# A change to a kernel

A Trainium2 kernel in raw Bass. Each change is traced through the code before it is run; then its result is given, and at the end why.

## The inputs

From the reference program:

~~~python
D_MODEL = 2048
BATCH = 1
SEQ = 256
DEPTH = 2
GRID_W = 64
A_HEAD_DIM = 128
A_WIDTH = D_MODEL // 2
A_HEADS = A_WIDTH // A_HEAD_DIM
HGRN_CHUNK = 64
B_WIDTH = D_MODEL // 2
B_GROUP_DIM = 128
B_GROUPS = B_WIDTH // B_GROUP_DIM
B_CHUNK = 128
IN0_COLS = 5 * A_WIDTH + 2 * B_WIDTH
MIX0_WIDTH = A_WIDTH + B_WIDTH
C_HEAD_DIM = 128
C_Q_HEADS = D_MODEL // C_HEAD_DIM
C_KV_HEADS = C_Q_HEADS // 4
C_GROUP = C_Q_HEADS // C_KV_HEADS
C_Q_BLOCK = 128
ROPE_THETA = 10000.0
IN1_COLS = (C_Q_HEADS + 2 * C_KV_HEADS) * C_HEAD_DIM
MIX1_WIDTH = C_Q_HEADS * C_HEAD_DIM
D_FF = 5632
CONV_W = 3
N_EVEN = (DEPTH + 1) // 2
N_ODD = DEPTH // 2
ALPHA = (2.0 * DEPTH) ** 0.25
BETA = (8.0 * DEPTH) ** -0.25
LN_EPS = 1e-5
RMS_EPS = 1e-6
DEPTH_2 = 1
D_RNN = 2048
RNN_BLOCKS = 16
RNN_BLOCK_W = D_RNN // RNN_BLOCKS
CONV_W_2 = 4
LRU_C = 8.0
HEAD_DIM = 128
HEADS_PER_GROUP = 8
DILATED_GROUPS = ((128, 1), (512, 4), (2048, 16))
N_GROUPS = len(DILATED_GROUPS)
ATTN_BLOCK = 128
def setup_inputs(seed=0):
    out = dict(first_inputs(seed))
    for name, value in second_inputs(seed + 1).items():
        if name != "x":
            out[name + "_2"] = value
    return out
def setup_inputs(seed=0):
    import zlib
    import numpy as np
    out = dict(_drawn_inputs(seed))
    spreads = {}
    factors = {'hgrn_lb_table': 4.589,
     'hgrn_norm_g': 8.0,
     'gmlp_ln_g': 8.0,
     'gmlp_ln_b': 8.0,
     'gmlp_bias': 8.0,
     'q_norm_g': 8.0,
     'k_norm_g': 8.0,
     'ffn_conv_b': 3.836,
     'b_rg_2': 8.0,
     'b_ig_2': 8.0,
     'ln_post_g_2': 3.938}
    for name, (base, spread) in spreads.items():
        noise = np.random.default_rng([zlib.crc32(name.encode()), seed]).standard_normal(out[name].shape)
        drawn = base * np.exp(spread * noise) if base else spread * noise
        out[name] = __import__('jax').numpy.asarray(drawn.astype(out[name].dtype))
    for name, factor in factors.items():
        out[name] = (out[name] * factor).astype(out[name].dtype)
    return out
~~~

## The kernel

This version passes the check below. Parts that the changes do not touch are left out, as marked.

~~~python
import math
from contextlib import ExitStack
import numpy as np
import concourse.bass as bass
from concourse import mybir
from concourse.alu_op_type import AluOpType as ALU
F32 = mybir.dt.float32
F32R = mybir.dt.float32r
I32 = mybir.dt.int32
ACT = mybir.ActivationFunctionType
AX = mybir.AxisListType.X
P = 128
T = 256
DM = 2048
MT = DM // P
# ... lines 16 to 18 left out
HT = 1024 // P
CK, CF = 4, 4
CHUNK = CK * CF * P
NRAW, NHI = 4, 3
ALPHA = (2.0 * 2) ** 0.25
LN_EPS, RMS_EPS = 1e-5, 1e-6
SEG = 64
NSEG = T // SEG
LRU_C = 8.0
WINDOWS = ((128, 1), (512, 4), (2048, 16))
STAGES = [("mix0_in", 14, 4), ("mix0_out", 4, 4),
          ("up0", 2 * FG, 4), ("down0", 4, FT // CK),
          ("attn_in", 6, 4), ("attn_out", 4, 4),
          ("up1", 2 * FG, 4), ("down1", 4, FT // CK),
          ("rnn_in", 8, 4), ("half0", 10, 4), ("half1", 10, 4), ("gates", 8, 4),
          ("dil_out", 4, 2), ("rnn_out", 4, 4), ("last_out", 4, 4)]
TASK0, CHUNK0, NTASK, NCHUNK_OF = {}, {}, {}, {}
_t = _c = 0
for _name, _n, _k in STAGES:
    TASK0[_name], CHUNK0[_name], NTASK[_name], NCHUNK_OF[_name] = _t, _c, _n, _k
    _t += _n
# ... lines 40 to 51 stand in the diff
BLOCK0 = {n: 4 * i for i, n in enumerate(BY_TOKEN)}
FEEDS = {"mix0_out": ("up0", 0), "down0": ("attn_in", 1), "attn_out": ("up1", 2), "down1": ("rnn_in", 3)}
FED_BY = {nxt: (name, occ) for name, (nxt, occ) in FEEDS.items()}
PARS = [("hgrn_lb_table", 3 * HT), ("hgrn_norm_g", HT),
        ("qk_norm_g", (16 + 4) // 2),
        ("ffn_conv_w", 2 * 3 * 2 * FT), ("ffn_conv_b", 2 * 2 * FT),
        ("conv_w_2", 4 * MT), ("conv_b_2", MT), ("b_rg_2", MT), ("b_ig_2", MT),
        ("lru_lambda_2", MT)]
PAR0, _c = {}, 0
for _name, _n in PARS:
    PAR0[_name] = _c
    _c += _n
NPAR = _c
ROWS = ["ln1_g0", "ln1_b0", "ln2_g0", "ln2_b0", "ln1_g1", "ln1_b1", "ln2_g1", "ln2_b1", "ln_pre", "ln_post"]
CONS = [("ident", P), ("seg_start", T), ("fw_mask", 4 * P), ("bw_mask", 4 * P),
        ("rope1_cos", T), ("rope1_sin", T),
# ... lines 68 to 70 left out
for _name, _n in CONS:
    CON0[_name] = _c
    _c += _n
NCON = _c
def program(nc, d):
    ctx = ExitStack()
    with ctx:
# ... lines 78 to 86 left out
        raw = place("w_raw", [P, NRAW, CHUNK])
        wlo = place("w_lo", [P, NRAW, CHUNK], F32R, raw0)
        whi = place("w_hi", [P, NHI, CHUNK], F32R)
        X0 = at[0]
        xhl = place("x_hi_lo", [P, MT, 2 * T], F32R)
        z = place("resid", [P, 2, DM])
# ... lines 93 to 99 left out
        ident = place("ident", [P, P])
# ... lines 101 to 103 left out
        nrg = place("rnn_cols", [P, 4 * MT])
# ... lines 105 to 116 left out
        acc = ctx.enter_context(nc.psum_tensor("acc", [P, 8, 2 * T], F32))
# ... lines 118 to 121 left out
        (row_g, row_b), end = over(W0, [[P, DM], [P, DM]])
        assert end <= W0 + WSIZE
        stats = small[:, 0:48].rearrange("p (b q s) -> p b q s", b=2, q=4)
        moments = small[:, 48:52].rearrange("p (b m) -> p b m", b=2)
        std, rst = small[:, 52:54], small[:, 54:56]
        parts = small[:, 56:64].rearrange("p (b q) -> p b q", b=2)
        warm, shift = small[:, 64:65], small[:, 66:68]
        (pre_row, u_tok), end = over(U0 + 4 * 56 * T, [[P, DM], [P, 2, DM]])
        assert end <= U0 + 4 * 80 * T
        (pre_squares,), _ = over(U0, [[P, 2, DM]])
        (last_squares,), _ = over(U0 + 4 * 32 * T, [[P, 2, DM]])
        (y_tok,), _ = over(U0 + 4 * 48 * T, [[P, 2, DM]])
        (post_row,), _ = over(U0 + 4 * 80 * T, [[P, DM]])
        def sem(name):
            return ctx.enter_context(nc.semaphore(name))
        raw_landed = [sem("raw_landed%d" % j) for j in range(NRAW)]
# ... lines 138 to 143 left out
        acc_free = sem("acc_free")
        moving_ready = sem("moving_ready")
# ... lines 146 to 151 left out
        x_hi = sem("x_hi")
# ... lines 153 to 157 left out
        ln_var = sem("ln_var")
        ln_std = sem("ln_std")
        ln_shift = sem("ln_shift")
        tok_norm = sem("tok_norm")
        x_tok = sem("x_tok")
        turned = sem("turned")
        z_norm = sem("z_norm")
        squares = sem("squares")
        out_ready = sem("out_ready")
# ... lines 167 to 177 left out
        def cast_chunk(act, n):
            act.wait_ge(raw_landed[n % NRAW], 16 * (n // NRAW + 1))
            if n >= NHI:
                act.wait_ge(chunk_used, n - NHI + 1)
            act.activation(whi[:, n % NHI, :], raw[:, n % NRAW, :], ACT.Copy).then_inc(weights_hi, 1)
        def split_chunk(dve, n):
            dve.wait_ge(weights_hi, n + 1)
            dve.tensor_tensor(wlo[:, n % NRAW, :], raw[:, n % NRAW, :], whi[:, n % NHI, :].bitcast(F32),
                              ALU.subtract).then_inc(weights_split, 1)
        def half_of(n, h):
            at0 = h * (CHUNK // 2)
            return [w[:, n % depth, at0:at0 + CHUNK // 2] for w, depth in ((raw, NRAW), (whi, NHI), (wlo, NRAW))]
        def cast_halves(act, n):
            for h, landed, done in ((0, half_landed[n], half_hi), (1, raw_landed[n], weights_hi)):
                src, hi, _ = half_of(n, h)
                act.wait_ge(landed, 16)
                act.activation(hi, src, ACT.Copy).then_inc(done, 1)
        def split_halves(dve, n):
            for h, landed, done in ((0, half_hi, half_split), (1, weights_hi, weights_split)):
                src, hi, lo = half_of(n, h)
                dve.wait_ge(landed, n + 1)
                dve.tensor_tensor(lo, src, hi.bitcast(F32), ALU.subtract).then_inc(done, 1)
        def drive(eng, name, piece, after_task, between=None, hold=False):
            per, nch = 2, NCHUNK_OF[name]
            evicts = eng is nc.vector
            for i in range(NTASK[name] // 2):
                for t in range(per):
                    for c in range(1, nch):
                        n = CHUNK0[name] + i * (per * nch) + t * nch + c
                        if between:
                            between(i, t, c)
                        last = t == 1 and i == NTASK[name] // 2 - 1
                        if not (last and hold and c == nch - 1) and n + 2 < NCHUNKS:
                            piece(eng, n + 2)
                        if c == nch - 1:
                            if (last or evicts) and after_task:
                                after_task(i, t, TASK0[name] + i * per + t, n)
                            if not (last and hold) and n + 3 < NCHUNKS:
                                piece(eng, n + 3)
                            if not (last or evicts) and after_task:
                                after_task(i, t, TASK0[name] + i * per + t, n)
        def multiply(pe, name, moving, ready=None, extra=None, banks_read=None, before_k=None, by_token=()):
            per, nch = 2, NCHUNK_OF[name]
            for i in range(NTASK[name] // 2):
                for t in range(per):
                    pe.wait_ge(acc_free, TASK0[name] + i * per + t + 1)
                    if banks_read:
                        banks_read(i, t)
                    for c in range(nch):
                        n = CHUNK0[name] + i * (per * nch) + t * nch + c
                        if extra:
                            extra(i, t, c)
                        if t == 0 and ready:
                            ready(pe, c)
                        pe.wait_ge(half_split if n < 2 else weights_split, n + 1)
                        if isinstance(i, int) and (i, t) in by_token:
                            token_chunk(c, n, 4 * t, nch).then_inc(chunk_used, 1)
                            continue
                        if n < 2:
                            places = [(2 * h + f, kk) for h in range(2) for kk in range(CK) for f in range(2)]
                        elif c < nch - 1:
                            places = [(f, kk) for kk in range(CK) for f in range(CF)]
# ... lines 240 to 258 stand in the diff
                                nc.tensor.matmul(*rest, start=False, stop=False)
                                last = nc.tensor.matmul(*both, start=False,
                                                        stop=(k == CK * nch - 1))
                        last.then_inc(chunk_used, 1)
        def token_chunk(c, n, bank0, nch):
            for kk in range(CK):
                k = CK * c + kk
                at0 = kk * CF * P
                hi, lo = whi[:, n % NHI, at0:at0 + CF * P], wlo[:, n % NRAW, at0:at0 + CF * P]
                for b in range(2):
                    dst = acc[:, bank0 + b, :]
                    x_hi_b, x_lo_b = (xhl[:, k, x0 + b * P:x0 + (b + 1) * P] for x0 in (0, T))
                    nc.tensor.matmul(dst, x_hi_b, hi, start=(k == 0), stop=False)
                    nc.tensor.matmul(dst, x_hi_b, lo, start=False, stop=False)
                    last = nc.tensor.matmul(dst, x_lo_b, hi, start=False, stop=(k == CK * nch - 1))
            return last
        def multiply_by_token(pe, name, moving, ready=None, banks_read=None):
            per, nch = 2, NCHUNK_OF[name]
            for i in range(NTASK[name] // 2):
                for t in range(per):
                    pe.wait_ge(acc_free, TASK0[name] + i * per + t + 1)
# ... lines 280 to 286 stand in the diff
                        pe.wait_ge(weights_split, n + 1)
                        if c < nch - 1:
                            places = [(b, kk) for kk in range(CK) for b in range(2)]
                        else:
                            places = [(b, kk) for b in range(2) for kk in range(CK)]
                        for b, kk in places:
                            o = token_products(moving, n, b, 4 * t + b, kk, CK * c + kk, nch)
# ... lines 294 to 300 stand in the diff
                                for kk in range(CK):
                                    o = token_products(moving, n, b, 4 * t + b, kk, CK * c + kk, nch)
                                if b == 1:
                                    o.then_inc(chunk_used, 1)
        def token_products(moving, n, b, bank, kk, k, nch):
            at0 = kk * CF * P
            w_hi, w_lo = whi[:, n % NHI, at0:at0 + CF * P], wlo[:, n % NRAW, at0:at0 + CF * P]
            x_hi_b, x_lo_b = (moving(k, x0 + b * P, x0 + (b + 1) * P) for x0 in (0, T))
            nc.tensor.matmul(acc[:, bank, :], x_hi_b, w_hi, start=(k == 0), stop=False)
            nc.tensor.matmul(acc[:, bank, :], x_hi_b, w_lo, start=False, stop=False)
            o = nc.tensor.matmul(acc[:, bank, :], x_lo_b, w_hi, start=False, stop=(k == CK * nch - 1))
            if k == CK * nch - 1 and b == 0:
                o.then_inc(block_done, 1)
            return o
        def x_moving(k, a, b):
            return xhl[:, k, a:b]
        def hid_moving(k, a, b):
            return hid[:, k, a:b]
        def ready_from(name):
            def ready(pe, c):
                pe.wait_ge(moving_ready, READY0[name] + c + 1)
# ... lines 322 to 324 left out
        def read_out(dst, bank):
            return nc.vector.tensor_reduce(dst, halves(bank), AX, ALU.add)
        def dve_store(first_tile):
            def after(i, t, task, n):
                nc.vector.wait_ge(chunk_used, n + 1)
                for f in range(CF):
                    o = read_out(u[:, bass.ds(first_tile + i * 8 + t * 4 + f, 1), :].squeeze(1), 4 * t + f)
                o.then_inc(acc_free, 1)
# ... lines 333 to 338 left out
        def lo_part(dve, q, src, count, dst=None):
            dst = xhl[:, 4 * q:4 * q + 4, :] if dst is None else dst
            dve.wait_ge(x_hi, count)
            nc.vector.tensor_tensor(dst[:, :, T:2 * T], src, dst[:, :, 0:T].bitcast(F32), ALU.subtract)\
                .then_inc(moving_ready, 1)
        def hi_part(act, q, src, dst=None):
            dst = xhl[:, 4 * q:4 * q + 4, :] if dst is None else dst
            nc.scalar.activation(dst[:, :, 0:T], src, ACT.Copy).then_inc(x_hi, 1)
        def wait_block(eng, name, q, b, n):
            if b == 0:
                eng.wait_ge(block_done, BLOCK0[name] + q + 1)
            else:
                eng.wait_ge(chunk_used, n + 1)
        def part(b, at0, n):
            return z[:, b, at0:at0 + n]
        def affine(dve, b, at0, n):
            zp = part(b, at0, n)
            dve.scalar_tensor_tensor(zp, zp, moments[:, b, 0:1], row_g[:, at0:at0 + n], ALU.subtract, ALU.mult)
            dve.drain()
            return dve.scalar_tensor_tensor(zp, zp, rst[:, b:b + 1], row_b[:, at0:at0 + n], ALU.mult, ALU.add)
        def group_cols(g):
            return GROUPS[g][0] * P, GROUPS[g][1] * P
        def group_affine(dve, nxt, g, b):
            at0, n = group_cols(g)
# ... lines 363 to 373 stand in the diff
            if b:
                o.then_inc(x_tok, 1)
        def group_norm(act, occ, g, b):
            zp = part(b, *group_cols(g))
            act.wait_ge(ln_shift, 2 * occ + b + 1)
            act.activation(zp, zp, ACT.Identity, bias=shift[:, b:b + 1], scale=rst[:, b:b + 1]).then_inc(tok_norm, 1)
        def dve_rstd(dve, count, b, n=1):
            dve.wait_ge(ln_std, count)
            dve.reciprocal(rst[:, b:b + n], std[:, b:b + n])
            dve.drain()
        def dve_shift(dve, b):
            dve.scalar_tensor_tensor(shift[:, b:b + 1], moments[:, b, 0:1], -1.0, rst[:, b:b + 1],
                                     ALU.mult, ALU.mult).then_inc(ln_shift, 1)
        def dve_store_half(hf):
            by_feature = dve_store(dil_tile(0, 0) if hf == 0 else None)
            def after(i, t, task, n):
# ... lines 390 to 394 left out
                first = dil_tile(hf, 2 * i + t)
                if (i, t) in V_BY_TOKEN:
                    for b in range(2):
                        o = dve.tensor_copy(flat(tiles(first + 2 * b, 2)), acc[:, 4 * t + b, :])
                else:
                    for f in range(CF):
                        o = read_out(u[:, first + f, :], 4 * t + f)
                o.then_inc(acc_free, 1)
            return after
        def dve_residual(name):
            occ = FEEDS[name][1]
            def after(i, t, task, n):
                dve, q = nc.vector, 2 * i + t
                if name == "mix0_out" and q == 0:
                    dve.wait_ge(z_landed, 16)
                for b in range(2):
                    zp = part(b, 512 * q, 512)
                    wait_block(dve, name, q, b, n)
                    o = dve.scalar_tensor_tensor(zp, zp, ALPHA, acc[:, 4 * t + b, :], ALU.mult, ALU.add)
                    if b:
                        o.then_inc(acc_free, 1)
                    dve.drain()
                    dve.bn_stats(stats[:, b, q, :], zp)
                    if q == 3:
                        dve.drain()
                        dve.bn_aggr(moments[:, b, :], stats[:, b].rearrange("p q s -> p (q s)")).then_inc(ln_var, 1)
                        if b == 0:
                            dve.wait_ge(rows_landed, 16 * (2 * occ + 2))
                        dve_rstd(dve, 2 * occ + b + 1, b)
# ... lines 424 to 444 stand in the diff
            pe.wait_ge(x_tok, NGROUP * FED_BY[nxt][1] + g + 1)
            for k in range(k0, k0 + n):
# ... lines 447 to 464 stand in the diff
                dve.wait_ge(pre_landed, 16)
# ... lines 466 to 484 stand in the diff
            def root(b):
                act.wait_ge(ln_var, 2 * occ + b + 1)
                act.activation(std[:, b:b + 1], moments[:, b, 1:2], ACT.Sqrt, bias=eps[:, 0:1]).then_inc(ln_std, 1)
            root(0)
            cast_chunk(act, CHUNK0[nxt] + 1)
            root(1)
            if name == "down1":
                for b in range(2):
                    for q in range(4):
                        act.wait_ge(z_norm, 4 * b + q + 1)
                        act.activation(pre_squares[:, b, 512 * q:512 * q + 512], part(b, 512 * q, 512), ACT.Square,
                                       accum_out=parts[:, b, q:q + 1]).then_inc(squares, 1)
                act.wait_ge(ln_var, 9)
# ... lines 498 to 520 stand in the diff
                        for dst, cn, n in ((cos1, "rope1_cos", T), (sin1, "rope1_sin", T)):
                            nc.scalar.dma_start(dst[:], d["con"][:, CON0[cn]:CON0[cn] + n]).then_inc(at_["con"], 16)
                if between:
                    between(i, t, c)
            return run
        def first_dve(name, between):
# ... lines 527 to 537 stand in the diff
                        for pad in (gpad, vpad):
                            dve.memset(pad[:, :, 0:1], 0.0)
                            dve.memset(pad[:, :, T + 1:T + 2], 0.0)
                        dve.drain()
                between(i, t, c)
            return run
        def load_row(act, dst, row, landed):
            act.dma_start(dst, d["rows"][row:row + 1, :].partition_broadcast(P)).then_inc(landed, 16)
        def tail_act(name):
            occ = FEEDS[name][1]
            def run(i, t, c):
                act = nc.scalar
                if (i, t, c) == (0, 1, 1):
                    if name.startswith("down"):
                        act.wait_ge(hid_ready, (int(name[4]) + 1) * FG + 1)
                    load_row(act, row_g[:], 2 * occ, rows_landed)
                    load_row(act, row_b[:], 2 * occ + 1, rows_landed)
                if name == "down1" and (i, t, c) == (1, 1, 9):
# ... lines 556 to 564 left out
        def conv(layer, pad, out, i, val, tiles):
# ... lines 566 to 568 left out
            def c(first, f):
                return par[:, bass.ds(first + i * 4 + f, 1)]
            for f in tiles:
                dve.tensor_scalar(out[:, f, :], pad[:, f, 1:T + 1], c(w0 + 2 * FT, f), c(b0, f),
                                  ALU.mult, ALU.add)
            for j in (0, 2):
                dve.drain()
                for f in tiles:
                    o = dve.scalar_tensor_tensor(out[:, f, :], pad[:, f, j:j + T], c(w0 + j * 2 * FT, f),
                                                 out[:, f, :], ALU.mult, ALU.add)
            return o
        def dve_pad(i, t, task, n):
            nc.vector.wait_ge(chunk_used, n + 1)
            for f in range(CF):
                o = read_out((vpad if t else gpad)[:, f, 1:T + 1], 4 * t + f)
            o.then_inc(acc_free, 1)
# ... lines 585 to 611 left out
        def pool_hidden(layer):
            pool = nc.gpsimd
            for i in loop(pool, FG):
# ... lines 615 to 620 left out
                pool.tensor_tensor(hid[:, bass.ds(i * 4, 4), T:2 * T], vconv[:],
                                   hid[:, bass.ds(i * 4, 4), 0:T].bitcast(F32), ALU.subtract)\
# ... lines 623 to 631 left out
        assert end <= X0 + 4 * MT * 2 * T
# ... lines 633 to 652 left out
        def utile(first, n, i):
            return u[:, bass.ds(i * n + first, n), :]
        def tiles(first, n=4):
            return u[:, first:first + n, :]
# ... lines 657 to 662 left out
        def hgrn_in_act(i, t, c):
# ... lines 664 to 669 left out
            if c == 1 and 0 <= j < 4:
                act.wait_ge(acc_free, j + 3)
                act.activation(tiles(F0 + 4 * j), tiles(F0 + 4 * j), ACT.Sigmoid).then_inc(hg["sig"], 1)
            if c == 1 and task == 2:
                for dst, row in ((gm_row_g, "gmlp_ln_g"), (gm_row_b, "gmlp_ln_b")):
                    act.dma_start(dst[:], d[row].partition_broadcast(P)).then_inc(gm["rows"], 16)
            if c == 2 and task == 6:
                act.wait_ge(gm["var"], 1)
                act.activation(std, moments[:, :, 1], ACT.Sqrt, bias=eps[:, 0:1]).then_inc(gm["std"], 1)
            if c == 2 and 0 <= task - 3 < 4:
                k = task - 3
                act.wait_ge(hg["ktok_ps"], k + 1)
                for b in range(2):
                    o = act.activation(flat(tiles(L0 + 4 * k + 2 * b, 2)), acc[:, b0 + b, :], ACT.Copy)
# ... lines 684 to 698 left out
            if c == 1 and GT0 <= j < GT0 + 2:
                act.wait_ge(acc_free, j + 3)
# ... lines 701 to 784 left out
        def dve_store_in(i, t, task, n):
# ... lines 786 to 793 left out
            o.then_inc(acc_free, 1)
# ... lines 795 to 813 left out
        def hgrn_in_pe(i, t, c):
            pe, task, b0 = nc.tensor, 2 * i + t, 4 * (1 - t)
            k = task - 3
            if c == 2 and 0 <= k < 4:
                pe.wait_ge(acc_free, task + 2)
# ... lines 819 to 827 left out
            if c == 1 and task == 11:
                pe.wait_ge(acc_free, task + 2)
                pe.wait_ge(gm["con"], 32)
                pe.wait_ge(gm["norm"], 1)
                for m in range(HT):
                    for n in range(2):
                        dst = acc[:, b0 + m // 2, (m % 2) * T + n * P:(m % 2) * T + (n + 1) * P]
# ... lines 835 to 850 left out
        def hgrn_act(act):
            act.wait_ge(acc_free, TASK0["mix0_out"] + 2)
# ... lines 853 to 921 left out
                lo_part(dve, q, tiles(UU0 - 8 + 4 * q), READY0["mix0_out"] + q - 1)
# ... lines 923 to 931 left out
            lo_part(dve, 0, tiles(Q0), READY0["mix0_out"] + 3)
# ... lines 933 to 936 left out
        def hgrn_pool(pool):
            hgrn_in_pool(pool)
            pool.wait_ge(chunk_used, CHUNK0["mix0_out"])
# ... lines 940 to 946 left out
        def hgrn_pe(pe):
# ... lines 948 to 964 left out
            pe.wait_ge(acc_free, TASK0["mix0_out"] + 2)
# ... lines 966 to 1021 left out
        def norm_turn_act(i, t, c):
# ... lines 1023 to 1025 left out
            if c == 1:
                act.wait_ge(acc_free, TASK0["attn_in"] + j + 3)
# ... lines 1028 to 1043 left out
        def norm_turn_dve(i, t, c):
# ... lines 1045 to 1051 left out
            elif c == 3:
# ... lines 1053 to 1061 left out
                dve.tensor_tensor(four, four, r_rn[:], ALU.mult).then_inc(at_["turned"], 1)
        def norm_turn_pe(i, t, c):
# ... lines 1064 to 1067 left out
            pe.wait_ge(acc_free, TASK0["attn_in"] + j + 3)
# ... lines 1069 to 1076 left out
        def attn_act(act):
            act.wait_ge(acc_free, TASK0["attn_out"] + 2)
# ... lines 1079 to 1082 left out
            for n in range(NUNIT + 1):
# ... lines 1084 to 1092 left out
                if n:
# ... lines 1094 to 1099 left out
                    act.activation(xhl[:, 2 * m:2 * m + 2, 0:T],
                                   acc[:, 6 + m % 2, :].rearrange("p (h n) -> p h n", h=2), ACT.Copy)\
                       .then_inc(x_hi if m % 2 else at_["hi"], 1)
        def attn_dve(dve):
            for n in range(NUNIT + 2):
# ... lines 1105 to 1122 left out
                if n >= 2:
                    m = n - 2
                    if m % 2:
                        dve.wait_ge(x_hi, READY0["attn_out"] + m // 2 + 1)
                    else:
                        dve.wait_ge(at_["hi"], m // 2 + 1)
                    dst = xhl[:, 2 * m:2 * m + 2, :]
                    o = dve.tensor_tensor(dst[:, :, T:2 * T], acc[:, 6 + m % 2, :].rearrange("p (h n) -> p h n", h=2),
                                          dst[:, :, 0:T].bitcast(F32), ALU.subtract)
                    o.then_inc(moving_ready if m % 2 else at_["lo"], 1)
# ... lines 1133 to 1137 left out
        def attn_pe(pe):
# ... lines 1139 to 1145 left out
            pe.wait_ge(acc_free, TASK0["attn_out"] + 1)
            pe.wait_ge(at_["turned"], NTURN)
            scores(0)
            scores(1)
            pe.wait_ge(acc_free, TASK0["attn_out"] + 2)
# ... lines 1151 to 1155 left out
            for n in range(NUNIT):
# ... lines 1157 to 1167 left out
                if n >= 2:
                    if n % 2:
                        pe.wait_ge(moving_ready, READY0["attn_out"] + n // 2)
# ... lines 1171 to 1177 left out
            pe.wait_ge(moving_ready, READY0["attn_out"] + 4)
# ... lines 1179 to 1184 left out
        def rnn_act(i, t, c):
            act, task = nc.scalar, 2 * i + t
            if c == 1 and task == 0:
                act.wait_ge(ru["abs"], 1)
                act.activation(nrg[:, TMP:TMP + MT], nrg[:, TMP:TMP + MT], ACT.Exp, scale=-1.0).then_inc(ru["e"], 1)
# ... lines 1190 to 1212 left out
            if c == 2 and task == 5:
                for dst, cn, n in ((cos2[:], "rope2_cos", T), (sin2[:], "rope2_sin", T), (mask0[:], "dil_mask0", 3 * P),
                                   (mask1[:], "dil_mask1", 3 * T)):
                    act.dma_start(dst, d["con"][:, CON0[cn]:CON0[cn] + n]).then_inc(dl["con"], 16)
            q = task - 5
            if c == 2 and 0 <= q < 4:
                act.wait_ge(acc_free, TASK0["rnn_in"] + 4 + q + 3)
# ... lines 1220 to 1249 left out
        def rnn_dve(i, t, c):
# ... lines 1251 to 1275 left out
            if c == 3 and 0 <= q < 4:
# ... lines 1277 to 1282 left out
                dve.scalar_tensor_tensor(xq, xq, 1.0, four(R0, q), ALU.add, ALU.mult).then_inc(ru["bsq"], 1)
# ... lines 1284 to 1295 left out
        def rnn_pe(i, t, c):
            pe, q = nc.tensor, 2 * i + t - 2
            if c == 1 and 0 <= q < 4:
                if q == 0:
                    pe.wait_ge(ru["con"], 16)
                pe.wait_ge(acc_free, TASK0["rnn_in"] + q + 4)
# ... lines 1302 to 1332 left out
        dl = {n: sem("dl_" + n) for n in ("con", "swap", "cos", "turned", "score_ps", "max", "exp", "prob",
# ... lines 1334 to 1353 left out
        def dil_dve(hf, i, t, c):
# ... lines 1355 to 1359 left out
            if c == 1 and w < 4:
# ... lines 1361 to 1370 left out
                dve.tensor_reduce(dmx[:, 1:2], dp1[:], AX, ALU.max)
# ... lines 1372 to 1383 left out
        def dil_pe(hf):
            def extra(i, t, c):
                pe, w, bank = nc.tensor, 2 * i + t, 4 * (1 - t)
                n = 4 * hf + w
                if c == 1 and w <= 4:
                    pe.wait_ge(acc_free, TASK0[DIL_DURING[hf]] + w + 2)
# ... lines 1390 to 1398 left out
                if c == 1 and w < 4:
                    if w == 0:
                        pe.wait_ge(dl["turned"], 6 * hf + 6)
# ... lines 1402 to 1407 left out
                if c == 3 and w < 4:
                    pe.wait_ge(dl["prob"], n + 1)
                    for g in range(3):
                        nc.tensor.transpose(acc[:, bank, g * P:(g + 1) * P], dp0[:, g * P:(g + 1) * P], ident[:])
                    for x in range(6):
                        o = nc.tensor.transpose(acc[:, bank + 1 + x // 4, (x % 4) * P:(x % 4 + 1) * P],
                                                dp1[:, x * P:(x + 1) * P], ident[:])
# ... lines 1415 to 1424 left out
        def dil_pool(hf):
            def run(pool):
                pool.wait_ge(dl["con"], 64)
                def cos(j):
                    pool.wait_ge(acc_free, j + (TASK0["half%d" % hf] + 3))
                    if hf or not isinstance(j, int):
                        pool.wait_ge(dl["turned"], j + 6 * hf)
# ... lines 1432 to 1445 left out
        def turn_act(hf):
            def between(i, t, c):
# ... lines 1448 to 1450 left out
                act.wait_ge(acc_free, j + (TASK0["half%d" % hf] + 3))
                if hf or not isinstance(j, int) or j:
                    act.wait_ge(dl["turned"], j + 6 * hf)
# ... lines 1454 to 1457 left out
        def turn_dve(hf):
            def between(i, t, c):
# ... lines 1460 to 1467 left out
                dve.tensor_tensor(turn_tiles(hf, j), t_rot[0:ROT], t_cos[0:ROT], ALU.add)\
                   .then_inc(dl["turned"], 1)
# ... lines 1470 to 1472 left out
        DX, GR, GA = 12, 3 * MT, 4 * MT
        def four_hidden(first):
            return hid[:, first:first + 4, :]
        def gates_act(i, t, c):
            act, task = nc.scalar, 2 * i + t
            if c == 1 and task >= 1:
                act.wait_ge(acc_free, TASK0["gates"] + task + 2)
# ... lines 1480 to 1485 left out
        def gates_dve(i, t, c):
            task = 2 * i + t
            if c == 3 and task in (5, 6):
                lo_part(nc.vector, 0, tiles(OD + 4 * (task - 5)), READY0["dil_out"] + task - 4,
                        four_hidden(DX + 4 * (task - 5)))
            dil_dve(1, i, t, c)
        def rnn_split_act(i, t, c):
            if i == 0:
                if t == 0:
                    nc.scalar.wait_ge(chunk_used, CHUNK0["dil_out"])
                for q in (2 * t, 2 * t + 1):
                    hi_part(nc.scalar, q, tiles(UX0 + 4 * q))
        def rnn_split_dve(i, t, c):
            if i == 0:
                for q in (2 * t, 2 * t + 1):
                    lo_part(nc.vector, q, tiles(UX0 + 4 * q), READY0["rnn_out"] + q + 1)
        def dve_gated(which):
            def after(i, t, task, n):
# ... lines 1504 to 1507 left out
                for f in range(CF):
                    o = read_out(etmp[:, f, :], 4 * t + f)
                o.then_inc(acc_free, 1)
                dve.drain()
                first, own = tiles(GA + 4 * q), tiles((GR if which else GA) + 4 * q)
                o = dve.tensor_tensor(own, own, etmp[:], ALU.mult)
                if which:
                    dve.drain()
                    dve.tensor_tensor(own, first, own, ALU.add).then_inc(merged, 1)
# ... lines 1517 to 1522 left out
        def merge_dve(i, t, c):
            q = 2 * i + t - 1
            if c == 2 and q >= 0:
                lo_part(nc.vector, q, tiles(GR + 4 * q), READY0["last_out"] + q + 1, four_hidden(4 * q))
        def act_last(i, t, task, n):
            act, q = nc.scalar, 2 * i + t
            for b in range(2):
                wait_block(act, "last_out", q, b, n)
                act.activation(last_squares[:, b, 512 * q:512 * q + 512], acc[:, 4 * t + b, :], ACT.Square,
                               accum_out=parts[:, b, q:q + 1])\
                   .then_inc(squares, 1)
                if q == 3:
                    act.wait_ge(ln_var, 10 + b)
                    act.activation(std[:, b:b + 1], moments[:, b, 0:1], ACT.Sqrt, bias=eps[:, 1:2], scale=1.0 / DM)\
                       .then_inc(ln_std, 1)
        def dve_last(i, t, task, n):
            dve, q = nc.vector, 2 * i + t
# ... lines 1540 to 1562 stand in the diff
            wd = d["weights"]
            for q in range(NRAW):
                sp.dma_start(tiles(L0 + 4 * q), d["x"][:, 4 * q:4 * q + 4, :]).then_inc(x_landed[q], 16)
                if q < 2:
                    for h, landed in enumerate((half_landed[q], raw_landed[q])):
                        sp.dma_start(half_of(q, h)[0], wd[q][:, h * (CHUNK // 2):(h + 1) * (CHUNK // 2)]).then_inc(landed, 16)
                else:
                    sp.dma_start(raw[:, q, :], wd[q]).then_inc(raw_landed[q], 16)
            sp.dma_start(par[:], d["par"]).then_inc(par_landed, 16)
            for dst, cn, n in ((ident[:], "ident", P), (seg1[:], "seg_start", T), (flat(fwm[:]), "fw_mask", 4 * P)):
                sp.dma_start(dst, d["con"][:, CON0[cn]:CON0[cn] + n]).then_inc(con_landed, 16)
            with sp.Fori(1, NCHUNKS // NRAW) as i:
                for s in range(NRAW):
                    sp.wait_ge(chunk_used, i * NRAW + s - (NRAW - 1))
                    sp.dma_start(raw[:, s, :], wd[bass.ds(i * NRAW + s, 1)].squeeze(0)).then_inc(raw_landed[s], 16)
            for b in range(2):
                for q in range(4):
                    sp.wait_ge(out_ready, 4 * b + q + 1)
                    sp.dma_start(d["out"][:, b, 512 * q:512 * q + 512], part(b, 512 * q, 512)).then_inc(out_stored, 16)
            sp.wait_ge(out_stored, 128)
        @block.gpsimd
        def _(pool):
            for name in on:
                if name.startswith("up"):
                    pool_hidden(int(name[2]))
                elif name == "mix0_in":
                    hgrn_pool(pool)
                elif name == "attn_in":
# ... lines 1591 to 1594 left out
        def _(act):
# ... lines 1596 to 1602 left out
            for name in on:
                if name in FEEDS:
                    tail = tail_act(name)
                    def tail_between(i, t, c):
                        if name == "mix0_out" and (i, t, c) == (0, 0, 1):
# ... lines 1608 to 1617 left out
                elif name == "dil_out":
                    drive(act, name, cast_chunk, None, between=rnn_split_act)
                    load_row(act, post_row[:], 9, post_landed)
                elif name == "rnn_out":
                    drive(act, name, cast_chunk, None, between=merge_act)
                    merge_act(2, 0, 1)
                elif name == "last_out":
                    drive(act, name, cast_chunk, act_last)
                elif name == "mix0_in":
                    drive(act, name, cast_chunk, None, between=hgrn_in_act)
                elif name == "attn_in":
                    drive(act, name, cast_chunk, None, between=first_act(name, norm_turn_act))
                elif name == "rnn_in":
# ... lines 1631 to 1641 left out
                if name == "mix0_in":
                    hgrn_act(act)
                elif name == "attn_in":
                    attn_act(act)
                elif name == "rnn_in":
                    rnn_act(4, 0, 2)
        @block.vector
        def _(dve):
            dve.memset(ones[:], 1.0)
            dve.memset(eps[:, 0:1], LN_EPS)
            dve.memset(eps[:, 1:2], RMS_EPS).then_inc(acc_free, 2)
# ... lines 1653 to 1659 left out
            for name in on:
                if name in FEEDS:
                    def residual_between(i, t, c):
# ... lines 1663 to 1665 left out
                        if name == "mix0_out" and (i, t, c) == (0, 0, 1):
                            lo_part(dve, 1, tiles(Q0 + 4), READY0[name] + 4)
# ... lines 1668 to 1675 left out
                elif name == "dil_out":
                    drive(dve, name, split_chunk, dve_gated(0), between=rnn_split_dve)
                elif name == "rnn_out":
                    drive(dve, name, split_chunk, dve_gated(1), between=merge_dve)
                    merge_dve(2, 0, 2)
                elif name == "last_out":
                    drive(dve, name, split_chunk, dve_last)
                elif name == "mix0_in":
                    drive(dve, name, split_chunk, dve_store_in, between=hgrn_in_dve)
                elif name == "attn_in":
                    drive(dve, name, split_chunk, dve_store(FIRST_TILE[name]), between=first_dve(name, norm_turn_dve))
                elif name == "rnn_in":
# ... lines 1688 to 1698 left out
                if name == "mix0_in":
                    hgrn_dve(dve)
                elif name == "attn_in":
                    attn_dve(dve)
                elif name == "rnn_in":
# ... lines 1704 to 1706 left out
        def _(pe):
            for name in on:
                if name in ("down0", "down1"):
                    multiply_by_token(pe, name, hid_moving, hid_from(int(name[4])))
                elif name == "dil_out":
                    multiply(pe, name, lambda k, a, b: hid[:, DX + k, a:b], ready_from(name))
                elif name == "last_out":
                    multiply_by_token(pe, name, hid_moving, ready_from(name))
                elif name == "mix0_out":
                    multiply_by_token(pe, name, lambda k, a, b: xhl[:, (k + HT) % MT, a:b], ready_from(name),
                                      hgrn_read)
                elif name == "attn_out":
# ... lines 1719 to 1725 left out
                elif name == "attn_in":
                    multiply(pe, name, x_moving, None, norm_turn_pe, norm_turn_read, turn_before(pe, name))
                elif name == "rnn_in":
                    multiply(pe, name, x_moving, None, rnn_pe, rnn_read, turn_before(pe, name))
                elif name == "mix0_in":
# ... lines 1731 to 1741 left out
def constants():
# ... lines 1743 to 1758 left out
    first = p % half < n2
# ... lines 1760 to 1763 left out
    first = p < rot // 2
# ... lines 1765 to 1778 left out
def kernel(**inputs):
# ... lines 1780 to 1788 left out
    first = [2, 3, 4, 5, 12, 13, 6, 7, 10, 11, 0, 1, 8, 9]
    w_in_ab, w_in_ab_rows = tasks(a["w_in_ab"][0]), tasks_by_row(a["w_in_ab"][0])
    parts = [w_in_ab[first[:4]], w_in_ab_rows[first[4:8]], w_in_ab[first[8:]], tasks_by_row(np.roll(a["w_out_ab"][0], -HT * P, 0)), tasks(a["ffn_up"][0], pairs), tasks_by_row(a["ffn_down"][0]),
# ... lines 1792 to 1822 left out
~~~

## The check

Each version is built for the chip and then run in the instruction-level simulator with its race detector on. The run must end, and the outputs must be finite and agree with the reference within bounds. A version can fail by a data race, a semaphore race, a deadlock, NaN or inf, wrong values, a read of memory that it has not written, or a refusal by the build. The simulator fills memory that was never written with NaN and refuses most reads of bytes that still belong to an earlier tile.

## Change 1, to the kernel above

~~~diff
--- before.py
+++ after.py
@@ -40,12 +40,14 @@
     _c += _n * _k
 NCHUNKS = _c
 assert NCHUNKS % NRAW == 0
-GROUPS = [(0, 2), (2, 2), (4, 4), (8, 4), (12, 4)]
-NGROUP, NPAIR = len(GROUPS), MT // 2
-TURN_BEFORE = {1: 1, 3: 2, 6: 3, 10: 4}
+GROUPS = [(0, 1), (1, 1), (2, 2), (4, 4), (8, 4), (12, 4)]
+PIECES = [(0, 1), (1, 1)] + [(k, 2) for k in range(2, MT, 2)]
+NGROUP, NPIECE = len(GROUPS), len(PIECES)
+PIECE_AT = {k: j for j, (k, _n) in enumerate(PIECES)}
+TURN_BEFORE = {1: 2, 3: 3, 6: 4, 10: 5}
 READY0, _t = {}, 0
-for _name, _n in (("mix0_in", 4), ("mix0_out", 4), ("up0", NPAIR), ("attn_in", NPAIR), ("attn_out", 4),
-                  ("up1", NPAIR), ("rnn_in", NPAIR), ("dil_out", 2), ("rnn_out", 4), ("last_out", 4)):
+for _name, _n in (("mix0_in", 4), ("mix0_out", 4), ("up0", NPIECE), ("attn_in", NPIECE), ("attn_out", 4),
+                  ("up1", NPIECE), ("rnn_in", NPIECE), ("dil_out", 2), ("rnn_out", 4), ("last_out", 4)):
     READY0[_name] = _t
     _t += _n
 BY_TOKEN = ("mix0_out", "down0", "attn_out", "down1", "last_out")
@@ -240,19 +242,27 @@
                         else:
                             places = [(f, kk) for f in range(CF) for kk in range(CK)]
                         first = before_k and isinstance(i, int) and (i, t) == (0, 0)
+                        if first and c == 0:
+                            before_k(0)
+                            for f in range(CF):
+                                pe.matmul(acc[:, 4 * t + f, 0:T], wlo[:, n % NRAW, f * CK * P:f * CK * P + P],
+                                          moving(0, 0, T), start=True, stop=False)
+                            before_k(0, 1)
                         if first and c == nch - 1:
                             for kk in range(CK):
                                 before_k(CK * c + kk)
                         for f, kk in places:
                             bank, k = 4 * t + f, CK * c + kk
-                            if first and c < nch - 1 and f == 0:
+                            if first and c < nch - 1 and f == 0 and k:
                                 before_k(k)
                             if n < 2 and (f, kk) == (2, 0):
                                 pe.wait_ge(weights_split, n + 1)
                             w0 = (f * CK + kk) * P
                             both = (acc[:, bank, :], whi[:, n % NHI, w0:w0 + P], moving(k, 0, 2 * T))
                             rest = (acc[:, bank, 0:T], wlo[:, n % NRAW, w0:w0 + P], moving(k, 0, T))
-                            if k == 0:
+                            if k == 0 and first:
+                                last = nc.tensor.matmul(*both, start=False, stop=False, skip_group_check=True)
+                            elif k == 0:
                                 nc.tensor.matmul(*both, start=True, stop=False)
                                 last = nc.tensor.matmul(*rest, start=False, stop=False)
                             else:
@@ -280,7 +290,8 @@
                     if banks_read:
                         banks_read(i, t)
                     last = t == 1 and i == NTASK[name] // 2 - 1
-                    for c in range(nch - 2 if last else nch):
+                    held = (3 if name == "down1" else 2) if last else 0
+                    for c in range(nch - held):
                         n = CHUNK0[name] + i * (per * nch) + t * nch + c
                         if t == 0 and ready:
                             ready(pe, c)
@@ -294,7 +305,7 @@
                         o.then_inc(chunk_used, 1)
                     if last:
                         for b in range(2):
-                            for c in (nch - 2, nch - 1):
+                            for c in range(nch - held, nch):
                                 n = CHUNK0[name] + i * (per * nch) + t * nch + c
                                 if b == 0:
                                     pe.wait_ge(weights_split, n + 1)
@@ -363,11 +374,11 @@
             if nxt == "rnn_in":
                 o = dve.scalar_tensor_tensor(u_tok[:, b, at0:at0 + n], part(b, at0, n), rst[:, b:b + 1],
                                              pre_row[:, at0:at0 + n], ALU.mult, ALU.mult)
-            elif g < 2:
+            elif g < 3:
                 o = affine(dve, b, at0, n)
             else:
                 zp = part(b, at0, n)
-                dve.wait_ge(tok_norm, 6 * FED_BY[nxt][1] + 2 * (g - 2) + b + 1)
+                dve.wait_ge(tok_norm, 6 * FED_BY[nxt][1] + 2 * (g - 3) + b + 1)
                 dve.tensor_tensor(zp, zp, row_g[:, at0:at0 + n], ALU.mult)
                 dve.drain()
                 o = dve.tensor_tensor(zp, zp, row_b[:, at0:at0 + n], ALU.add)
@@ -424,21 +435,28 @@
                         if name == "down1":
                             dve_pre_affine(dve, b)
                         else:
+                            group_affine(dve, FEEDS[name][0], 0, b)
                             dve_shift(dve, b)
-                            group_affine(dve, FEEDS[name][0], 0, b)
+                            for g in (1,) if b else (1, 2):
+                                group_affine(dve, FEEDS[name][0], g, b)
             return after
         def dve_pre_affine(dve, b):
             for q in range(4):
                 affine(dve, b, 512 * q, 512).then_inc(z_norm, 1)
-        def pair_ps(j):
-            return acc[:, 4 + j % 4, :].rearrange("p (k n) -> p k n", k=2)
-        def pair_lo(dve, nxt, j):
+        def piece_ps(j):
+            k, n = PIECES[j]
+            at0 = k % 2 * T
+            return acc[:, 4 + k // 2 % 4, at0:at0 + n * T].rearrange("p (k n) -> p k n", k=n)
+        def piece_lo(dve, nxt, j):
+            k, n = PIECES[j]
             dve.wait_ge(x_hi, READY0[nxt] + j + 1)
-            dst = xhl[:, 2 * j:2 * j + 2, :]
-            dve.tensor_tensor(dst[:, :, T:2 * T], pair_ps(j), dst[:, :, 0:T].bitcast(F32), ALU.subtract)               .then_inc(moving_ready, 1)
-        def pair_hi(act, nxt, j):
-            act.wait_ge(turned, NPAIR * FED_BY[nxt][1] + j + 1)
-            act.activation(xhl[:, 2 * j:2 * j + 2, 0:T], pair_ps(j), ACT.Copy).then_inc(x_hi, 1)
+            dst = xhl[:, k:k + n, :]
+            dve.tensor_tensor(dst[:, :, T:2 * T], piece_ps(j), dst[:, :, 0:T].bitcast(F32), ALU.subtract)\
+               .then_inc(moving_ready, 1)
+        def piece_hi(act, nxt, j):
+            k, n = PIECES[j]
+            act.wait_ge(turned, NPIECE * FED_BY[nxt][1] + j + 1)
+            act.activation(xhl[:, k:k + n, 0:T], piece_ps(j), ACT.Copy).then_inc(x_hi, 1)
         def group_turn(pe, nxt, g):
             src = u_tok if nxt == "rnn_in" else z
             k0, n = GROUPS[g]
@@ -447,18 +465,19 @@
                 for b in range(2):
                     o = pe.transpose(acc[:, 4 + k // 2 % 4, (k % 2) * T + b * P:(k % 2) * T + (b + 1) * P],
                                      src[:, b, k * P:(k + 1) * P], ident[:])
-                if k % 2:
+                if n == 1 or k % 2:
                     o.then_inc(turned, 1)
         def turn_before(pe, nxt):
-            def before_k(k):
+            def before_k(k, part=0):
                 if k in TURN_BEFORE:
                     group_turn(pe, nxt, TURN_BEFORE[k])
-                if k % 2 == 0:
-                    pe.wait_ge(moving_ready, READY0[nxt] + k // 2 + 1)
+                if k in PIECE_AT:
+                    pe.wait_ge(x_hi if k == 0 and part == 0 else moving_ready, READY0[nxt] + PIECE_AT[k] + 1)
             return before_k
         def norm_pe(pe, nxt):
             keep_clock(pe, 16)
             group_turn(pe, nxt, 0)
+            group_turn(pe, nxt, 1)
         def norm_dve(dve, name):
             nxt = FEEDS[name][0]
             if name == "down1":
@@ -466,19 +485,21 @@
                 dve.wait_ge(squares, 8)
                 dve.tensor_reduce(moments[:, :, 0], parts[:], AX, ALU.add).then_inc(ln_var, 1)
                 dve_rstd(dve, 9, 0, 2)
-                group_affine(dve, nxt, 0, 0)
-                group_affine(dve, nxt, 0, 1)
-            group_affine(dve, nxt, 1, 0)
-            pair_lo(dve, nxt, 0)
-            group_affine(dve, nxt, 1, 1)
-            group_affine(dve, nxt, 2, 0)
-            pair_lo(dve, nxt, 1)
-            group_affine(dve, nxt, 2, 1)
+                for g in range(2):
+                    for b in range(2):
+                        group_affine(dve, nxt, g, b)
+            piece_lo(dve, nxt, 0)
+            for b in range(2) if name == "down1" else (1,):
+                group_affine(dve, nxt, 2, b)
+            piece_lo(dve, nxt, 1)
+            group_affine(dve, nxt, 3, 0)
+            piece_lo(dve, nxt, 2)
+            group_affine(dve, nxt, 3, 1)
             split_chunk(dve, CHUNK0[nxt] + 1)
-            for j in (2, 3):
-                pair_lo(dve, nxt, j)
+            for j in (3, 4):
+                piece_lo(dve, nxt, j)
             for b in range(2):
-                group_affine(dve, nxt, 3, b)
+                group_affine(dve, nxt, 4, b)
             split_chunk(dve, CHUNK0[nxt] + 2)
         def norm_act(act, name):
             nxt, occ = FEEDS[name]
@@ -498,23 +519,23 @@
                 act.activation(std[:], moments[:, :, 0], ACT.Sqrt, bias=eps[:, 1:2], scale=1.0 / DM).then_inc(ln_std, 1)
             norms = name != "down1"
             if norms:
-                group_norm(act, occ, 2, 0)
-            pair_hi(act, nxt, 0)
+                group_norm(act, occ, 3, 0)
+            piece_hi(act, nxt, 0)
+            piece_hi(act, nxt, 1)
             if norms:
-                for g, b in ((2, 1), (3, 0), (3, 1)):
+                group_norm(act, occ, 3, 1)
+            piece_hi(act, nxt, 2)
+            if norms:
+                for g, b in ((4, 0), (4, 1), (5, 0), (5, 1)):
                     group_norm(act, occ, g, b)
-            pair_hi(act, nxt, 1)
-            if norms:
-                for b in range(2):
-                    group_norm(act, occ, 4, b)
-            for j in (2, 3):
-                pair_hi(act, nxt, j)
+            for j in (3, 4):
+                piece_hi(act, nxt, j)
             cast_chunk(act, CHUNK0[nxt] + 2)
         def first_act(name, between):
             def run(i, t, c):
                 if isinstance(i, int) and (i, t) == (0, 0) and c < 3:
-                    for j in (2 * c + 2, 2 * c + 3):
-                        pair_hi(nc.scalar, name, j)
+                    for j in (2 * c + 3, 2 * c + 4):
+                        piece_hi(nc.scalar, name, j)
                     if name == "rnn_in" and c == 1:
                         nc.scalar.dma_start(w_gates[:], d["w_gates"]).then_inc(ru["con"], 16)
                     if name == "attn_in" and c == 1:
@@ -527,11 +548,11 @@
             def run(i, t, c):
                 dve = nc.vector
                 if isinstance(i, int) and (i, t) == (0, 0) and c < 3:
-                    for j in (2 * c + 2, 2 * c + 3):
-                        pair_lo(dve, name, j)
+                    for j in (2 * c + 3, 2 * c + 4):
+                        piece_lo(dve, name, j)
                     if c == 1:
                         for b in range(2):
-                            group_affine(dve, name, 4, b)
+                            group_affine(dve, name, 5, b)
                 if isinstance(i, int) and (i, t, c) == (0, 0, 2):
                     if name.startswith("up"):
                         dve.drain()
@@ -1540,23 +1561,23 @@
             if q == 0:
                 dve.wait_ge(post_landed, 16)
             for b in range(2):
-                dve.wait_ge(squares, 8 + 2 * q + b + 1)
                 if q == 3:
-                    dve.tensor_reduce(moments[:, b, 0:1], parts[:, b, :], AX, ALU.add).then_inc(ln_var, 1)
+                    wait_block(dve, "last_out", q, b, n)
+                else:
+                    dve.wait_ge(squares, 8 + 2 * q + b + 1)
                 o = dve.tensor_tensor(y_tok[:, b, 512 * q:512 * q + 512], acc[:, 4 * t + b, :],
                                       post_row[:, 512 * q:512 * q + 512], ALU.mult)
-                if b:
-                    o.then_inc(acc_free, 1)
-                if q == 3:
+                if q < 3:
                     if b:
-                        final_parts(dve, 0, (2, 3))
+                        o.then_inc(acc_free, 1)
+                else:
+                    dve.wait_ge(squares, 8 + 2 * q + b + 1)
+                    dve.tensor_reduce(moments[:, b, 0:1], parts[:, b, :], AX, ALU.add).then_inc(ln_var, 1)
                     dve_rstd(dve, 10 + b, b)
-                    final_parts(dve, b, range(4) if b else range(2))
-        def final_parts(dve, b, quarters):
-            for q in quarters:
-                zp = part(b, 512 * q, 512)
-                dve.scalar_tensor_tensor(zp, y_tok[:, b, 512 * q:512 * q + 512], rst[:, b:b + 1], zp,
-                                         ALU.mult, ALU.add).then_inc(out_ready, 1)
+                    for at0 in range(0, DM, 512):
+                        zp = part(b, at0, 512)
+                        dve.scalar_tensor_tensor(zp, y_tok[:, b, at0:at0 + 512], rst[:, b:b + 1], zp,
+                                                 ALU.mult, ALU.add).then_inc(out_ready, 1)
         FIRST_TILE = {"mix0_in": 0, "attn_in": 0, "rnn_in": 0, "half0": D0, "half1": D0 - 16, "gates": GR}
         @block.sync
         def _(sp):
~~~

### Trace

1. The diff, hunk by hunk.
 - Tables: `GROUPS` has 6 entries, `PIECES` 9, `TURN_BEFORE` is shifted, and `READY0` uses `NPIECE`.
 - `multiply`: four early lo-weight matmuls go to banks 0–3, columns 0:T. The k = 0 products lose `start=True`, and `before_k(0)` moves out.
 - `multiply_by_token`: `held` is 3 for down1's last task (semaphores `chunk_used`, `block_done`).
 - `group_affine`: threshold 3 and new `tok_norm` indices.
 - `dve_residual`: group order.
 - `piece_ps`/`piece_lo`/`piece_hi`: bank 4 + k//2%4, slices of `xhl`, semaphores `x_hi`, `moving_ready`, `turned`.
 - `group_turn`, `turn_before`, `norm_pe`, `norm_dve`, `norm_act`, `first_act`, `first_dve`: regrouped calls.
 - `dve_last`: at q = 3 the accumulator is read before the `squares` wait, and the last `acc_free` increment goes.

2. Counts. `PIECES` is (0,1), (1,1), (2,2) … (14,2), which is 2 + 7 = 9. `drive` starts c at 1, so `(2*c+3, 2*c+4)` gives 5,6 at c=1 and 7,8 at c=2. `norm_*` handles 0–4. Each piece therefore runs once: 9 increments each of `x_hi` and `moving_ready`, matching `READY0`. `turned` increments at `n == 1 or k % 2`: k=0, 1, 3, 5 … 15, again 9, matching `NPIECE * FED_BY[nxt][1] + j + 1`. `x_tok` gets one increment per group, 6, in the order g = 0..5.

3. `tok_norm`. ACT issues (3,0), (3,1), (4,0), (4,1), (5,0), (5,1). The wait `6*occ + 2*(g-3) + b + 1` gives 1..6 in that order. Groups 0–2 never pass through `group_norm`, and `affine` handles them whole. Every column is normalised once: closed.

4. Early matmuls in `multiply`. Is the data there? `pe.wait_ge(... weights_split, n + 1)` precedes them. `before_k(0)` waits `x_hi` ≥ READY0+1, which is ACT's write of `xhl[:, 0:1, 0:T]`, exactly what `moving(0, 0, T)` reads. DVE meanwhile writes T:2T, which is disjoint. `before_k(0, 1)` waits `moving_ready` before the 2T-wide product. The weight offset `f*CK*P` equals `(f*CK+kk)*P` at kk=0.

5. Do columns T:2T then accumulate onto old sums? The start matmul covers only 0:T. The Trainium skill's PSUM page says a first-flag matmul clears the bits of the whole 2 KiB bank over the written quadrants, while setting only its own columns. So the k=0 `both` with `start=False` adds in 0:T and overwrites in T:2T. Order per bank is start first, then the rest, and each f has its own bank. `rest` for k=0 is not issued a second time. `skip_group_check=True` covers that one product; how it treats later ones is not shown.

6. Deadlock in the first task, with PE order: turn 0, turn 1, x_hi(0), lo(0), k=0; at k=1 turn 2, lo(1); k=2 lo(2); k=3 turn 3; k=4 lo(3); k=6 turn 4, lo(4); k=8 lo(5); k=10 turn 5, lo(6); then 12 and 14.
 - DVE order: lo0, g2 b=1, lo1, g3 b0, lo2, g3 b1, split, lo3, lo4, g4, split, lo5, lo6, g5, lo7, lo8.
 - ACT order: norm(3,0), hi0, hi1, norm(3,1), hi2, norms 4 and 5, hi3, hi4, cast, hi5 ….
 - Turn 2 needs g2 b=1, which follows lo0, which needs hi0 and hence turn 0. lo2 needs hi2 after turn 2. g3 b1 needs norm(3,1), before hi2. Turn 4 needs g4 after lo4 after turn 3. Turn 5 needs g5 after lo6 after turn 4. No cycle.
 - For down1, g0 and g1 for both b precede lo0, and g2 follows for both b. This also has no cycle.

7. Bank reuse. Turn 4 writes banks 4 and 5 at k=6; `moving_ready` for piece 3 was waited at k=4, so pieces 0–2 are read. Turn 5 writes banks 6 and 7 at k=10; piece 5 was waited at k=8. Turn 0 into bank 4 follows `x_tok` from `group_affine` b=1, which follows the residual reads of banks 4 and 5. Closed.

8. `held = 3`. Chunks c=8,9,10 stay resident: `whi` has 3 slots and `wlo` 4. Chunk 10 was cast at c=8, waiting only for chunk 7. At c=9 ACT casts CHUNK0[rnn_in], waiting for chunk 8, whose `chunk_used` comes in the b=1 pass. That pass needs only chunks already split, so PE proceeds. Raw loads run one slot further behind. `block_done` still rises at k=43, b=0. `pre_row` is loaded at `(1, 1, 9)` in left-out lines. By then ACT has passed the c=8 cast, which waited for chunk 7. No new ordering fault is visible.

9. `dve_last`, q=3. `wait_block` gives block_done 20 for b=0 and `chunk_used` for b=1, so the sums are final. `squares` 15 and 16, `ln_var` 10 and 11, `ln_std` 10 and 11 match `act_last`. The fourth quarter of `y_tok` is followed by a reduce, a reciprocal and a drain before it is read. `out_ready` rises in (b, q) order, as the sync queue expects. No later task waits on the dropped `acc_free` increment.

10. Bank sharing between engines. Pieces 0 and 1 share bank 4 in columns 0:T and T:2T. `group_turn(pe, nxt, 1)` may write T:2T while ACT reads 0:T in `piece_hi(0)`. ACT's hi1 may overlap DVE's lo0. In `dve_last`, DVE and ACT read the same bank with nothing between. By byte, the first two pairs are disjoint and the third is read against read, so no value changes by order. The skill's PSUM page says that such same-bank, same-quadrant overlaps raise a collision on the chip, reads included. Whether the simulator counts disjoint columns or two reads as a conflict is not settled by the lines, so this remains the open risk.

11. `dve_residual`. `dve_shift` now follows `group_affine` 0; it reads only moments and `rst`, which were drained in `dve_rstd`. ACT's `group_norm` waits `ln_shift` and touches columns from 512 on, while DVE's early groups stay below 512. Closed.

12. Weighing. Counts, order, values and slot lifetimes all close. The riskiest new access is the k=0 product with `start=False`, closed by the early `start=True` matmul in each bank. What remains is step 10's bank sharing, possible rather than certain as a simulator failure, since no bytes conflict. The forecast is a pass with real doubt; failing that, a bank conflict.

Verdict before the run: it passes the check (chance of passing: 64 in 100).

### Result

The version failed with a data race.

~~~text
PsumBankConflict: PSUM bank conflict (core 0): PE WRITE(acc) and the earlier Activation READ(acc) both use PSUM bank 4, partitions 0-31, and nothing orders them: the earlier instruction is Activation instruction #152 and engine PE is only synchronized with Activation instructions through #150.
Prior Instruction I-699 : ACT Activation wait:S[turned]>=1 out=[dt.float32r@x_hi_lo_52_set:[[8192, 128], [1, 256]]] in=[dt.float32@acc_set+2048:[[4096, 128], [1, 256]], 0, 1, 0] func=ActivationFunctionType.Copy  update:S[x_hi]++1
Current Instruction I-8989 :  PE Matmult wait:S[x_tok]>=2 out=[dt.float32@acc_set+2304:[[4096, 128], [1, 128]]] in=[dt.float32@ident_57_set:[[128, 128], [1, 128]], dt.float32@resid_53_set+128:[[4096, 128], [1, 128]]] start_tensor_calc=True stop_tensor_calc=True is_transpose=True tile_size=(128, 128) tile_position=(0, 0) 
~~~

## Trying a fix

Step 10 names it: I-699 is `piece_hi(0)` reading bank 4 at 2048, I-8989 is `group_turn(pe, nxt, 1)` writing it at 2304; PE knows Activation only through #150, not #152. Concurrently handled pieces need separate banks; `dve_last` needs its `squares` wait before the read.

~~~diff
--- before.py
+++ after.py
@@ -447,5 +447,5 @@
             k, n = PIECES[j]
             at0 = k % 2 * T
-            return acc[:, 4 + k // 2 % 4, at0:at0 + n * T].rearrange("p (k n) -> p k n", k=n)
+            return acc[:, 4 + j % 4, at0:at0 + n * T].rearrange("p (k n) -> p k n", k=n)
         def piece_lo(dve, nxt, j):
             k, n = PIECES[j]
@@ -464,5 +464,5 @@
             for k in range(k0, k0 + n):
                 for b in range(2):
-                    o = pe.transpose(acc[:, 4 + k // 2 % 4, (k % 2) * T + b * P:(k % 2) * T + (b + 1) * P],
+                    o = pe.transpose(acc[:, 4 + min(k, k // 2 + 1) % 4, (k % 2) * T + b * P:(k % 2) * T + (b + 1) * P],
                                      src[:, b, k * P:(k + 1) * P], ident[:])
                 if n == 1 or k % 2:
@@ -1562,8 +1562,5 @@
                 dve.wait_ge(post_landed, 16)
             for b in range(2):
-                if q == 3:
-                    wait_block(dve, "last_out", q, b, n)
-                else:
-                    dve.wait_ge(squares, 8 + 2 * q + b + 1)
+                dve.wait_ge(squares, 8 + 2 * q + b + 1)
                 o = dve.tensor_tensor(y_tok[:, b, 512 * q:512 * q + 512], acc[:, 4 * t + b, :],
                                       post_row[:, 512 * q:512 * q + 512], ALU.mult)
@@ -1572,5 +1569,4 @@
                         o.then_inc(acc_free, 1)
                 else:
-                    dve.wait_ge(squares, 8 + 2 * q + b + 1)
                     dve.tensor_reduce(moments[:, b, 0:1], parts[:, b, :], AX, ALU.add).then_inc(ln_var, 1)
                     dve_rstd(dve, 10 + b, b)
~~~

Pieces 0 to 8 take banks 4, 5, 6, 7, 4, 5, 6, 7, 4, and each reused bank has had its earlier piece's `moving_ready` waited by PE. ACT and DVE then handle neighbouring pieces in different banks, and `dve_last` reads after ACT. No semaphore count changes. The remaining risks are the unguarded group check after the early k = 0 matmuls, the `held` chunks and left-out users of banks 4 to 7. A pass is likelier than not. Chance of passing: 77 in 100.

The patched version stopped with an error in the simulator.

~~~text
RuntimeError: I-9008: start=False matmul into acc outside an open accumulation group in that PSUM bank (none started, already stopped, or the data belongs to another group): missing start=True?
~~~

### A second try, on top of the first

The bank fault is gone; a second one that it hid now shows. I-9008 is a `start=False` matmul into `acc` with no open group there. The early `wlo` matmuls start only columns 0:T of banks 0 to 3, the k = 0 `both` writes 0:2T under `skip_group_check=True`, and from k = 1 `both` is checked again, so I-9008 is likely the first of those: no group was started over T:2T. A second start there would clear the bank's bits and lose the sum in 0:T, and widening the skip would hide the check. A 2T-wide start opens both halves, and its low half is ready at `moving_ready`. So the early block and the unstarted product are the faulty lines; single pieces, the regrouping and `held` stay.

~~~diff
--- before.py
+++ after.py
@@ -243,10 +243,4 @@
                             places = [(f, kk) for f in range(CF) for kk in range(CK)]
                         first = before_k and isinstance(i, int) and (i, t) == (0, 0)
-                        if first and c == 0:
-                            before_k(0)
-                            for f in range(CF):
-                                pe.matmul(acc[:, 4 * t + f, 0:T], wlo[:, n % NRAW, f * CK * P:f * CK * P + P],
-                                          moving(0, 0, T), start=True, stop=False)
-                            before_k(0, 1)
                         if first and c == nch - 1:
                             for kk in range(CK):
@@ -254,5 +248,5 @@
                         for f, kk in places:
                             bank, k = 4 * t + f, CK * c + kk
-                            if first and c < nch - 1 and f == 0 and k:
+                            if first and c < nch - 1 and f == 0:
                                 before_k(k)
                             if n < 2 and (f, kk) == (2, 0):
@@ -261,7 +255,5 @@
                             both = (acc[:, bank, :], whi[:, n % NHI, w0:w0 + P], moving(k, 0, 2 * T))
                             rest = (acc[:, bank, 0:T], wlo[:, n % NRAW, w0:w0 + P], moving(k, 0, T))
-                            if k == 0 and first:
-                                last = nc.tensor.matmul(*both, start=False, stop=False, skip_group_check=True)
-                            elif k == 0:
+                            if k == 0:
                                 nc.tensor.matmul(*both, start=True, stop=False)
                                 last = nc.tensor.matmul(*rest, start=False, stop=False)
@@ -469,9 +461,9 @@
                     o.then_inc(turned, 1)
         def turn_before(pe, nxt):
-            def before_k(k, part=0):
+            def before_k(k):
                 if k in TURN_BEFORE:
                     group_turn(pe, nxt, TURN_BEFORE[k])
                 if k in PIECE_AT:
-                    pe.wait_ge(x_hi if k == 0 and part == 0 else moving_ready, READY0[nxt] + PIECE_AT[k] + 1)
+                    pe.wait_ge(moving_ready, READY0[nxt] + PIECE_AT[k] + 1)
             return before_k
         def norm_pe(pe, nxt):
~~~

Each bank of the first task now starts with `both` over 0:2T, as in the passing kernel, after `moving_ready` covers piece 0; every later product finds an open group. DVE's first low part waits only for `x_hi`, so no cycle forms, and no increment count changes. The bank rotation stays and has passed the earlier conflict. Left open are the `held` chunks, the left-out users of the banks and `dve_last`, none of them reached in the second run. Chance of passing: 83 in 100.

The patched version passed the check.

In the passing run the simulator reported no bank conflict and no group error; the version was not run on a chip. The patch cures the bank fault, but gives up the early `wlo` products and the early read in `dve_last`. By the chip's bits that early block summed rightly, so "the faulty lines" holds only for the simulator's check, and the second patch removes no wrong sum that a chip would give. "None of them reached" is false: `hgrn_in_act` reads `acc` before I-9008. No run tested `held` or `dve_last` alone.

## Why change 1 failed

The deciding rule, in the message and the skill's PSUM page, goes by bank and quadrant, not by bytes. PE's turn 1 waited for an increment of DVE's `group_affine`, which does not wait for ACT's read of piece 0. Before the change k = 0 and k = 1 were both written before `turned` rose, so nothing could read the bank between them.

The second error has a rule of the simulator: a checked `start=False` matmul needs an open group over the data that it adds onto. The chip goes by the bits alone: the early start clears the whole bank, so the k = 0 product adds in 0:T and overwrites in T:2T. Before the change the 2T-wide `start=True` product satisfied both rules.

On a chip, overlapping accesses of the first fault would raise `PSUM_COLLISION` and mostly corrupt ACT's read; whether they overlap in time was not run.

The trace in hindsight. Step 10 named the exact pair: turn 1 "may write T:2T while ACT reads 0:T in `piece_hi(0)`". It then judged by bytes: "no value changes by order". That is false by the page it cited, where disjoint columns of one bank × quadrant still collide and readers get wrong data. That the simulator's rule was "not settled by the lines" was true: the printed check names a data race and no bank conflict, and it is the result that shows disjoint columns count. Comparing the `x_tok` wait with `piece_hi`'s completion would have shown no ordering edge, and step 12 should have ranked this first. Its sentence that counts, order, values and slot lifetimes "all close" was false for the order, and "since no bytes conflict" repeats step 10's error.

Step 5 was right about the chip's bits and left open how the group check "treats later ones". The first try's run ended on that check, yet step 12 called the k = 0 product "closed by the early `start=True` matmul" and its forecast left the check out.

Step 7 closed bank reuse after testing turns 0, 4 and 5 but not turn 1, the turn that reuses bank 4 at once.

The other pairs of step 10 are the same hazard: hi1 against lo0 in bank 4, and in `dve_last` a DVE read of the accumulator after `wait_block` only, beside ACT's `Square`. No message reports them. The patched version has neither: pieces 0 and 1 use different banks, and the `squares` wait precedes DVE's read again.

To carry over. When a transpose group is split so that its halves signal separately, check whether two pieces released at different times share a PSUM bank and quadrant, whatever columns they use. If they do, each pair of accesses there by different engines, reads included, must be ordered by a wait or a chain of waits; otherwise give the pieces separate banks. When a group's start is narrowed, check later wider products against the simulator's group check as well as the chip's bits.
